# A change to a kernel

A Trainium2 kernel in raw Bass. Each change is traced through the code before it is run; then its result is given, and at the end why.

## The inputs

From the reference program:

~~~python
D_MODEL = 1024
BATCH = 1
SEQ = 512
DEPTH = 2
N_HEADS = 4
HEAD_DIM = D_MODEL // N_HEADS
BLOCK = 128
D_FF = 2816
N_EXPERTS = 8
TOP_K = 2
D_FF_EXPERT = D_FF // 4
PLE_DIM = 256
N_A = DEPTH // 2
N_B = DEPTH - N_A
N_DENSE = (DEPTH + 1) // 2
N_MOE = DEPTH // 2
DEEPNORM_ALPHA = (2.0 * DEPTH) ** 0.25
DEEPNORM_BETA = (8.0 * DEPTH) ** -0.25
FORGET_BIAS_INIT = 2.0
LN_EPS = 1e-5
kernel_name = "yoco_stickbreak_fox_moe_deepnorm"
_drawn_inputs = setup_inputs
def setup_inputs(seed: int = 0) -> dict:
    key = jax.random.key(seed)
    ks = jax.random.split(key, 20)
    d = D_MODEL
    f32 = jnp.float32
    sd = d ** -0.5
    beta = DEEPNORM_BETA
    nrm = lambda k, shape: jax.random.normal(k, shape, f32)
    x = nrm(ks[0], (BATCH, SEQ, d))
    p = nrm(ks[1], (DEPTH, BATCH, SEQ, PLE_DIM))
    qkv_col_scale = jnp.concatenate([jnp.ones((2 * d,), f32), jnp.full((d,), beta, f32)])
    a_w_qkv = nrm(ks[2], (N_A, d, 3 * d)) * sd * qkv_col_scale
    a_w_o = nrm(ks[3], (N_A, d, d)) * sd * beta
    kvf_col_scale = jnp.concatenate([jnp.ones((d,), f32), jnp.full((d,), beta, f32),
                                     jnp.ones((N_HEADS,), f32)])
    kvf_w = nrm(ks[4], (d, 2 * d + N_HEADS)) * sd * kvf_col_scale
    kvf_b_f = FORGET_BIAS_INIT + 0.1 * nrm(ks[5], (N_HEADS,))
    b_w_q = nrm(ks[6], (N_B, d, d)) * sd
    b_w_o = nrm(ks[7], (N_B, d, d)) * sd * beta
    ffn_w_gu = nrm(ks[8], (N_DENSE, d, 2 * D_FF)) * sd
    ffn_w_down = nrm(ks[9], (N_DENSE, D_FF, d)) * (D_FF ** -0.5) * beta
    moe_w_router = nrm(ks[10], (N_MOE, d, N_EXPERTS)) * sd
    moe_w_gu = nrm(ks[11], (N_MOE, N_EXPERTS, d, 2 * D_FF_EXPERT)) * sd
    moe_w_down = nrm(ks[12], (N_MOE, N_EXPERTS, D_FF_EXPERT, d)) * (D_FF_EXPERT ** -0.5) * beta
    ple_w_proj = nrm(ks[13], (DEPTH, PLE_DIM, d)) * (PLE_DIM ** -0.5) * beta
    ple_w_gate = nrm(ks[14], (DEPTH, d, d)) * sd
    ln_g = 1.0 + 0.02 * nrm(ks[15], (DEPTH, 2, d))
    ln_b = 0.02 * nrm(ks[16], (DEPTH, 2, d))
    return {"x": x, "p": p, "a_w_qkv": a_w_qkv, "a_w_o": a_w_o,
            "kvf_w": kvf_w, "kvf_b_f": kvf_b_f, "b_w_q": b_w_q, "b_w_o": b_w_o,
            "ffn_w_gu": ffn_w_gu, "ffn_w_down": ffn_w_down,
            "moe_w_router": moe_w_router, "moe_w_gu": moe_w_gu, "moe_w_down": moe_w_down,
            "ple_w_proj": ple_w_proj, "ple_w_gate": ple_w_gate,
            "ln_g": ln_g, "ln_b": ln_b}
def setup_inputs(seed=0):
    import zlib
    import numpy as np
    out = dict(_drawn_inputs(seed))
    spreads = {}
    factors = {'kvf_b_f': 64.0}
    for name, (base, spread) in spreads.items():
        noise = np.random.default_rng([zlib.crc32(name.encode()), seed]).standard_normal(out[name].shape)
        drawn = base * np.exp(spread * noise) if base else spread * noise
        out[name] = jnp.asarray(drawn.astype(out[name].dtype))
    for name, factor in factors.items():
        out[name] = (out[name] * factor).astype(out[name].dtype)
    return out
~~~

## The kernel

This version passes the check below. Parts that the changes do not touch are left out, as marked.

~~~python
from contextlib import ExitStack
import concourse.bass as bass
from concourse import mybir
F32 = mybir.dt.float32
R32 = mybir.dt.float32r
U32 = mybir.dt.uint32
I32 = mybir.dt.int32
ACT = mybir.ActivationFunctionType
ALU = mybir.AluOpType
AX = mybir.AxisListType
P = 128
SEQ = 512
D = 1024
KD = D // P
TT = SEQ // P
# ... lines 16 to 19 left out
KF = FF // P
NE = 8
FE = 704
FW = 512
FR = FE - FW
KE = -(-FE // P)
# ... lines 26 to 34 left out
RAW = 4
SPLIT = 2
DEEP = 4
CH = 1536
# ... lines 39 to 47 left out
BASE, SIZE, COUNT, NEXT_SIZE = {}, {}, {}, {}
# ... lines 49 to 60 left out
def by_tiles(eng, count, body):
    with eng.If(count < 2):
        body(1)
    with eng.Else():
        with eng.If(count < 3):
            body(2)
        with eng.Else():
            body(4)
def experts(nc, eng):
    return nc.Fori(0, NE, engines=[eng.engine], hint_back_edge=True, head_slot={eng.engine: 0})
# ... lines 71 to 74 left out
def low_count(e, c):
    return L0 + 12 * e + c + 1
def chunk_size(c):
    return (1536, 1536, 1024, 1536, 1536, 1024)[c] if c < 6 else 1536
def rest_bank(t, n):
# ... lines 80 to 85 stand in the diff
    return half * (2 if n <= 2 else 4) + t
def share(t, n):
    return 1 if t < n - 1 else TT - n + 1
DRAINED, _n = {}, 0
for _name in ("q0", "k0", "v0", "o0", "gu", "down", "proj0", "gate0", "q1", "k1", "v1", "o1", "proj1", "turn", "gate1"):
# ... lines 91 to 93 left out
for _name in ("q0", "k0", "gu", "q1", "k1"):
    OUT_HI[_name] = _n
    _n += COUNT[_name]
EARLY = ("q0", "o0", "gu", "gate0", "q1", "o1")
# ... lines 98 to 122 left out
def build(nc, x, p, a_w_qkv, a_w_o, kvf_w, kvf_b_f, b_w_q, b_w_o, ffn_w_gu, ffn_w_down,
          moe_w_router, moe_w_gu, moe_w_down, ple_w_proj, ple_w_gate, ln_g, ln_b, out):
    with ExitStack() as ctx:
        base = (nc.sbuf_base + 63) // 64 * 64
        place = [base]
        def at(name, shape, dt, offset):
            return nc.alloc_sbuf_tensor_at(name, shape, dt, offset=offset)
# ... lines 130 to 136 left out
        def sem(name):
            return ctx.enter_context(nc.semaphore(name))
        x_exact = sb("x_exact", [P, KD, SEQ])
        work0 = place[0]
        x_hi = sb("x_hi", [P, KD, SEQ], R32)
        x_lo = sb("x_lo", [P, KD, SEQ], R32)
        raw = [sb(f"raw{i}", [P, CH]) for i in range(RAW)]
        w_hi = [sb(f"w_hi{i}", [P, CH], R32) for i in range(SPLIT)]
        w_lo = [sb(f"w_lo{i}", [P, CH], R32) for i in range(SPLIT)]
# ... lines 146 to 190 left out
        tiles_f = [sb(f"tiles_f{i}", [P, NE + 1]) for i in range(2)]
        tiles_i = sb("tiles_i", [P, NE + 1], I32)
# ... lines 193 to 195 left out
        G = (place[0] + 63) // 64 * 64
        KB = 1024
# ... lines 198 to 214 left out
        he = at("he", [P, TT, KE * P], F32, G + 16 * KB)
        het_hi = at("het_hi", [P, KE, SEQ], R32, G + 28 * KB)
        het_lo = at("het_lo", [P, KE, SEQ], R32, G + 40 * KB)
        xg = at("xg", [P, TT, D], F32, G + 52 * KB)
        x_rows = at("x_rows", [P, TT, D], F32, G + 68 * KB)
        y_tok = [at(f"y_tok{t}", [P, D], F32, (y_mem if t < 2 else G + 8 * KB) + 4 * t * KB) for t in range(TT)]
# ... lines 221 to 226 left out
        store_i = at("store_i", [P, TT], I32, G + 92 * KB + 640)
# ... lines 228 to 230 left out
        tile_ids = at("tile_ids", [P, SLOT_TILES], F32, G + 43 * KB)
        spare = at("spare", [P, 1], F32, G + 43 * KB + 256)
        logits_e = at("logits_e", [NE, SEQ], F32, G + 94 * KB)
        place_c = at("place_c", [P, SLOT_TILES], F32, G + 93 * KB + 256)
        past = [at(f"past{i}", [P, SLOT_TILES], F32, G + 93 * KB + 512 + 256 * i) for i in range(2)]
        w_hi += [at(f"w_hi{i}", [P, CH], R32, G + (68 + 12 * (i - SPLIT)) * KB) for i in range(SPLIT, DEEP)]
        w_lo += [at(f"w_lo{i}", [P, CH], R32, G + (74 + 12 * (i - SPLIT)) * KB) for i in range(SPLIT, DEEP)]
        g_row = at("g_row", [P, D], F32, G + 52 * KB)
        b_row = at("b_row", [P, D], F32, G + 56 * KB)
        y_one = at("y_one", [P, TT, D], F32, G + 16 * KB)
        y_two = at("y_two", [P, TT, D], F32, G + 32 * KB)
        row_stats = at("row_stats", [P, 5, TT], F32, G + 92 * KB + 672)
        proj_tok = at("proj_tok", [P, TT, D], F32, G)
        x_mem = base
# ... lines 245 to 249 left out
        gate_hi = w_hi + [at(f"gate_hi{i}", [P, 2 * 512], R32, lo_mem + 4 * i * KB) for i in range(RAW)]
        gate_lo = w_lo + [at(f"gate_lo{i}", [P, 2 * 512], R32, raw_mem + 6 * i * KB) for i in range(RAW)]
# ... lines 252 to 264 left out
        WB = [(m + 1) * P for m in range(TT)]
        OB = [sum(WB[:m]) for m in range(TT)]
        bank = [ctx.enter_context(nc.psum_tensor(f"bank{i}", [P, 512], F32)) for i in range(8)]
        x_dram = nc.dram_tensor("x_dram", (SEQ, D), F32, kind="Internal").ap()
        y_dram = nc.dram_tensor("y_dram", (2 * SEQ + P, D), F32, kind="Internal").ap()
# ... lines 270 to 278 left out
        chunk_done = sem("chunk_done")
# ... lines 280 to 350 left out
        split_step = sem("split_step")
        one_hot = sem("one_hot")
        list_done = sem("list_done")
        list_step = sem("list_step")
# ... lines 355 to 360 stand in the diff
        xg_turned = sem("xg_turned")
        xg_hi_ready = sem("xg_hi_ready")
        xg_ready = sem("xg_ready")
        silu_ready = sem("silu_ready")
        he_ready = sem("he_ready")
        he_turned = sem("he_turned")
        het_hi_ready = sem("het_hi_ready")
        het_ready = sem("het_ready")
        banks_out = sem("banks_out")
        rows_stored = sem("rows_stored")
        y_stored = sem("y_stored")
        y_free = sem("y_free")
# ... lines 373 to 402 left out
        def _(sp_eng):
# ... lines 404 to 466 left out
            q0 = BASE["moe"] // RAW
# ... lines 468 to 474 left out
            with experts(nc, sp_eng) as e:
                for c in range(6):
# ... lines 477 to 479 left out
                    src = moe_w_gu[0][bass.ds(e, 1), k0 * P:(k0 + nk) * P, col:col + FW]
# ... lines 481 to 483 left out
                for c in (6, 7):
                    s, raw_at = c % SLOTS, flat(c % SLOTS, 4, 2 * FR)
                    src = moe_w_gu[0][bass.ds(e, 1), (c - 6) * 4 * P:(c - 5) * 4 * P, :]
# ... lines 487 to 491 left out
                for c in range(4):
                    full, r0, col = (3, 2)[c // 2], c // 2 * 3 * P, c % 2 * 512
                    raw_free(e, 8 + c)
                    src = moe_w_down[0][bass.ds(e, 1), r0:r0 + full * P, col:col + 512]
# ... lines 496 to 498 left out
                    if c >= 2:
                        src = moe_w_down[0][bass.ds(e, 1), (KE - 1) * P:FE, col:col + 512]
# ... lines 501 to 517 left out
            sp_eng.wait_ge(y_stored, 16 * TT * NE)
            for t in range(TT):
                if t == 2:
                    sp_eng.wait_ge(x3_turned, 2)
                sp_eng.dma_start(y_one[:, t, :], y_dram[t * P:(t + 1) * P, :]).then_inc(y_first_loaded[t], 16)
                sp_eng.dma_start(y_two[:, t, :], y_dram[SEQ + t * P:SEQ + (t + 1) * P, :]).then_inc(y_loaded[t], 16)
# ... lines 524 to 535 left out
        def _(pool):
# ... lines 537 to 548 left out
            for t, op, fill, mult, step in cuts:
                pool.affine_select(out=t[:, :], in_=t[:, :], pattern=[[step, P]], compare_op=op, fill=fill,
                                   base=0, channel_multiplier=mult).then_inc(built, 1)
# ... lines 552 to 565 left out
            first_count = pool.value_load(tiles_i[0:1, 0:1], min_val=1, max_val=TT)
            pool.wait_ge(list_ready, 1)
            pool.wait_ge(rows_stored, 16 * TT)
            def gather_rows(rows, count_e):
                def body(n):
                    for t in range(n):
                        pool.indirect_dma_start(
                            xg[:, t, :], None, x_dram,
                            bass.IndirectOffsetOnAxis(ap=rows[:, t:t + 1], axis=0)
                        ).then_inc(xg_loaded, 16 * share(t, n))
                by_tiles(pool, count_e, body)
            def gather(e, indexed_to):
                pool.tensor_copy(gather_i[:, :], token_i[:, bass.ds(TT * e, TT)]).then_inc(indexed, 1)
# ... lines 579 to 592 stand in the diff
            gather(1, 1)
            with nc.Fori(0, NE - 1, engines=[pool.engine], hint_back_edge=True, head_slot={pool.engine: 0}) as e:
                pool.wait_ge(xg_turned, TT * e + 2 * TT)
                gather(e + 2, 2 * e + 2)
                store_rows(e, 2 * e + 3)
                pool.wait_ge(y_stored, 16 * TT * e + 16 * TT)
                pool.nop().then_inc(y_free, 1)
            store_rows(NE - 1, 2 * NE)
            pool.wait_ge(y_stored, 16 * TT * NE)
            pool.nop().then_inc(y_free, 1)
        @block.tensor
        def _(pe):
            def mm3(o, s_hi, s_lo, m_hi, m_lo, start, stop):
                pe.matmul(o, s_hi, m_hi, start=start, stop=False, skip_group_check=True)
                pe.matmul(o, s_hi, m_lo, start=False, stop=False, skip_group_check=True)
                return pe.matmul(o, s_lo, m_hi, start=False, stop=stop, skip_group_check=True)
# ... lines 609 to 617 left out
            def tiles(name, m_hi, m_lo, ahead=0, slots=SPLIT, arriving=None, between={}, mixed_before=None):
                def step(q, i, j, last):
                    if arriving is not None and isinstance(i, int) and i == 0 and j < 2:
# ... lines 621 to 625 left out
                        for k in range(KD + LAG):
                            if k in (0, LAG):
                                weights(q, k // LAG)
                            if k < KD:
                                pe.wait_ge(turned_lo if name == "q0" else x_ready, arriving + k + 1)
                            for c, kk in ((0, k), (1, k - LAG)):
                                if 0 <= kk < KD:
# ... lines 633 to 635 left out
                                    if kk == KD - 1:
                                        mm.then_inc(chunk_done, 1)
# ... lines 638 to 654 left out
                    mm.then_inc(chunk_done, 1)
# ... lines 656 to 658 left out
            def value_chunk(l, c):
# ... lines 660 to 662 left out
                for t in range(TT):
                    for k in range(4):
                        w, kk = slice(k * 256, (k + 1) * 256), c % 2 * 4 + k
# ... lines 666 to 670 left out
                mm.then_inc(chunk_done, 1)
# ... lines 672 to 732 left out
            tiles("q0", x_hi, x_lo, arriving=0, between={3: turn_ln})
            tiles("k0", x_hi, x_lo, ahead=1)
            def scores_a(h):
                for g, n in enumerate(reversed(range(TT))):
# ... lines 737 to 745 left out
                    pe.matmul(bank[g][:, 0:P], turn_r[:, :], mask_r[:, :], start=False, stop=True,
                              skip_group_check=True).then_inc(z_done, 1)
# ... lines 748 to 790 left out
            def down_step(q, i, j, last):
# ... lines 792 to 794 left out
                for k in range(KF // 2):
                    w, kk = slice(k * P, (k + 1) * P), j % 2 * (KF // 2) + k
# ... lines 797 to 826 left out
            def scores_b(h):
                pe.wait_ge(sides_ready, h + 1)
                for m in range(TT):
# ... lines 830 to 839 left out
                    pe.matmul(bank[m][:, m * P:WB[m]], turn_r[:, :], mask_r[:, :],
                              start=False, stop=True, skip_group_check=True).then_inc(z2_done, 1)
# ... lines 842 to 892 left out
            for m in range(TT):
                mm = pe.matmul(bank[7][:, (m + 1) * NE:(TT + 1) * NE].rearrange("p (t e) -> p t e", e=NE), ones[:, :],
                               sel_any[:, m:m + 1, :].to_broadcast([P, TT - m, NE]), start=False, stop=m == TT - 1,
                               skip_group_check=True)
# ... lines 897 to 910 left out
            def count(e):
                return pe.value_load(tiles_i[0:1, bass.ds(e, 1)], min_val=1, max_val=TT)
# ... lines 913 to 920 left out
            def turn_x(e, count_e):
                def body(n):
                    pe.wait_ge(first_turned, e + 1)
                    pe.nop().then_inc(xg_turned, share(0, n))
                    for t in range(1, n):
                        if t >= 2:
                            pe.wait_ge(xg_ready, TT * e + t - 1)
# ... lines 928 to 954 stand in the diff
                    pe.wait_ge(he_ready, 8 * e + half * TT + t + 1)
                    for i, k in enumerate(range(KE)[hidden_tiles(half)]):
                        mm = pe.transpose(bank[hidden_bank(half, t, n)][:, i * P:(i + 1) * P],
                                          he[:, t, k * P:(k + 1) * P], ident[:, :])
                    mm.then_inc(he_turned, share(t, n))
            def expert(e):
                here, after = count(e), count(e + 1)
                def body(n):
                    for c in range(8):
                        expert_weights(e, c)
                        if c == 0:
                            pe.wait_ge(xg_ready, TT * e + TT)
                            pe.wait_ge(banks_out, 8 * e + (4 if n <= 2 else 8))
                        if c == 3:
                            pe.wait_ge(banks_out, 8 * e + 8)
# ... lines 970 to 976 stand in the diff
                    expert_weights(e, 8)
                    pe.wait_ge(het_ready, 8 * e + TT)
                    if n > 2:
                        pe.wait_ge(he_ready, 8 * e + 2 * TT)
                    for t in range(n):
                        mm = second_half(t, 0, n)
                    mm.then_inc(chunk_done, 1)
                    turn_hidden(e, 1, n)
                    if n <= 2:
# ... lines 986 to 988 left out
                        mm.then_inc(chunk_done, 1)
                    if n > 2:
                        pe.wait_ge(het_ready, 8 * e + 2 * TT)
                    turn_first(e + 1)
                    pe.wait_ge(het_ready, 8 * e + 2 * TT)
                    turn_x(e + 1, after)
                    for c in range(2 if n <= 2 else 1, 4):
# ... lines 996 to 1000 left out
                        mm.then_inc(chunk_done, 1)
                by_tiles(pe, here, body)
            pe.wait_ge(list_ready, 1)
            def turn_all(n):
                for t in range(n):
# ... lines 1006 to 1010 left out
                    if t == 0:
                        mm.then_inc(first_turned, 1)
                        pe.wait_ge(first_turned, 1)
                        pe.nop().then_inc(xg_turned, share(0, n))
                    else:
                        mm.then_inc(xg_turned, share(t, n))
# ... lines 1017 to 1020 left out
            pe.wait_ge(banks_out, 8 + 8 * NE)
# ... lines 1022 to 1049 left out
        def _(act):
            def split_hi(q, j, n, last64=None):
                act.wait_ge(raw_loaded[j], 16 * (q + 1))
                if not isinstance(q, int) or 4 * q + j >= SPLIT:
                    act.wait_ge(chunk_done, 4 * q + j - 1)
                if last64 is None:
                    act.copy(w_hi[j % 2][:, 0:n], raw[j][:, 0:n]).then_inc(hi_ready, 1)
                else:
                    act.wait_ge(last_loaded[j // 2], last64)
                    act.copy(w_hi[j % 2][:, 0:1024], raw[j][:, 0:1024])
                    act.copy(w_hi[j % 2][0:FE_LAST, 1024:1536], raw[j][0:FE_LAST, 1024:1536]).then_inc(hi_ready, 1)
# ... lines 1061 to 1194 left out
            tiles_hi("q0", q_hi, SCALE)
# ... lines 1196 to 1232 left out
            def gu_step(q, i, j, last):
# ... lines 1234 to 1241 left out
                act.wait_ge(chunk_done, 4 * q + j + 1)
                act.activation(h_tmp[j // 2][:, :], bank[j - 1][:, :], ACT.Silu).then_inc(gated, 1)
                act.wait_ge(hidden, m + 1)
                act.copy(h_hi[:, m, :], h_tmp[j // 2][:, :]).then_inc(out_hi, 2)
# ... lines 1246 to 1263 left out
            def turned_b(h, m):
                act.wait_ge(w_turned, TT * h + m + 1)
                src = bank[m][:, 0:WB[m]].rearrange("p (n t) -> p n t", t=P)
                act.copy(wt[:, 0:m + 1, DT * h, m * P:(m + 1) * P], src).then_inc(wt_hi_ready, 1)
# ... lines 1268 to 1284 left out
            def rows_out(j):
                act.wait_ge(chunk_done, BASE["proj1"] + j + 1)
# ... lines 1287 to 1292 left out
            for t in range(TT):
                act.wait_ge(rows_turned, t + 1)
                act.copy(x_rows[:, t, 0:512], bank[ROW_BANKS[t]][:, :])
                act.copy(x_rows[:, t, 512:1024], bank[ROW_BANKS[t] + 1][:, :]).then_inc(rows_copied, 1)
# ... lines 1297 to 1307 left out
            q0 = BASE["moe"] // RAW
            act.wait_ge(tiles_ready, 1)
            def count(e):
                return act.value_load(tiles_i[0:1, bass.ds(e, 1)], min_val=1, max_val=TT)
            def x_high(e, count_e):
                def body(n):
                    for t in range(n):
                        if t:
# ... lines 1316 to 1324 stand in the diff
                e, c = (e, c) if c < 12 else (e + 1, c - 12)
                j, s = c % DEEP, ring[c % SLOTS]
                act.wait_ge(raw_loaded[c % SLOTS], 16 * slot_loads(e, c))
                act.wait_ge(chunk_done, L0 + 12 * e + c + 1 - DEEP)
                if c in (10, 11):
                    act.wait_ge(last_loaded[c - 10], 16 * e + 16)
                if c in (6, 7):
                    act.wait_ge(rest_loaded[c - 6], 16 * e + 16)
                n = chunk_size(c)
                act.copy(w_hi[j][:, 0:n], s[:, 0:n]).then_inc(hi_ready, 1)
# ... lines 1335 to 1357 stand in the diff
            def second_product(e, count_e):
                def body(n):
                    for c in range(2, 4):
                        deep_hi(e, 8 + c + DEEP - 1)
                        act.wait_ge(chunk_done, 4 * q0 + 12 * e + 8 + c + 1)
# ... lines 1363 to 1370 stand in the diff
                by_tiles(act, count_e, body)
            act.wait_ge(rows_stored, 16 * TT)
            act.wait_ge(chunk_done, 4 * q0)
            deep_hi(0, 1)
            act.activation(x_back[0][:, :], x_rows[:, 0, :], ACT.Copy, scale=ALPHA).then_inc(x_scaled, 1)
            x_high(0, count(0))
            act.wait_ge(x_scaled, 1)
            deep_hi(0, 2)
            act.nop().then_inc(banks_out, 8)
            act.wait_ge(padded, 1)
            act.preload_act_table_set("silu_and_others")
            with experts(nc, act) as e:
                here, after = count(e), count(e + 1)
# ... lines 1384 to 1386 left out
            def gate_high(c):
                s, n = c if c < SLOTS else c - RAW, SIZE["gate1"]
                act.wait_ge(raw_loaded[s], 16 * ((L0 // RAW if s < RAW else 0) + 12 // SLOTS * NE + (1 if c < SLOTS else 2)))
                if c == RAW - 1:
                    act.wait_ge(chunk_done, BASE["gate1"])
                else:
                    act.wait_ge(xg_ready, TT * NE + TT)
                act.copy(gate_hi[c][:, 0:n], ring[s][:, 0:n]).then_inc(hi_ready, 1)
# ... lines 1395 to 1438 left out
        def _(dve):
            def minus(dst, a, b):
                return dve.tensor_tensor(dst, a, b, ALU.subtract)
            def split_lo(q, j, n, last64=False):
                dve.wait_ge(hi_ready, 4 * q + j + 1)
                if last64:
                    minus(w_lo[j % 2][:, 0:1024], raw[j][:, 0:1024], w_hi[j % 2][:, 0:1024].bitcast(F32))
                    minus(w_lo[j % 2][0:FE_LAST, 1024:1536], raw[j][0:FE_LAST, 1024:1536],
                          w_hi[j % 2][0:FE_LAST, 1024:1536].bitcast(F32)).then_inc(lo_ready, 1)
                else:
                    minus(w_lo[j % 2][:, 0:n], raw[j][:, 0:n], w_hi[j % 2][:, 0:n].bitcast(F32)).then_inc(lo_ready, 1)
# ... lines 1450 to 1461 left out
            def low(dst, psum, hi, scale=1.0):
                return dve.scalar_tensor_tensor(out=dst, in0=psum, scalar=scale, in1=hi.bitcast(F32),
                                                op0=ALU.mult, op1=ALU.subtract)
# ... lines 1465 to 1605 left out
            tiles_lo("q0", q_hi, q_lo, SCALE, between={3: copy_ln})
# ... lines 1607 to 1684 left out
            def sides():
# ... lines 1686 to 1692 left out
                low(t_side[32:64, :], c[32:64, :], t_side[32:64, :]).then_inc(side_step, 1)
# ... lines 1694 to 1702 left out
            def weights_b(h, m):
# ... lines 1704 to 1708 left out
                dve.tensor_scalar(z, z, row_inv[:, m:m + 1], None, ALU.mult).then_inc(w_ready, 1)
            def turned_b(h, m):
                dve.wait_ge(wt_hi_ready, TT * h + m + 1)
                src = bank[m][:, 0:WB[m]].rearrange("p (n t) -> p n t", t=P)
                t = slice(m * P, (m + 1) * P)
                low(wt[:, 0:m + 1, DT * h + 1, t], src, wt[:, 0:m + 1, DT * h, t]).then_inc(wt_ready, 1)
# ... lines 1715 to 1756 left out
            dve.tensor_tensor(sel_any[:, 0:TT, :], sel[:, 0, :, :], sel[:, 1, :, :], ALU.add).then_inc(route_step, 1)
            dve.wait_ge(ranked, 1)
            for t in range(TT):
                op = dve.tensor_tensor(slot_all[:, t, :], bank[7][:, t * NE:(t + 1) * NE], lane_slots[:, :], ALU.add)
            op.then_inc(slot_step, 1)
            counts = bank[7][:, TT * NE:(TT + 1) * NE]
            for b in tiles_f:
                dve.memset(b[:, NE:], 1.0)
            dve.tensor_scalar(tiles_f[0][:, 0:NE], counts, float(P), 1.0, ALU.is_gt, ALU.add).then_inc(slot_step, 1)
# ... lines 1766 to 1772 stand in the diff
                dve.tensor_reduce(slot_f[:, c, :], sel[:, c, :, :], AX.X, ALU.add)
            dve.scalar_tensor_tensor(out=tiles_f[0][:, 0:NE], in0=counts, scalar=3.0 * P, in1=tiles_f[1][:, 0:NE],
                                     op0=ALU.is_gt, op1=ALU.add).then_inc(slot_step, 1)
            dve.wait_ge(slot_step, 4)
            dve.tensor_copy(slot_i[:, :, :], slot_f[:, :, :]).then_inc(slots_ready, 1)
            dve.tensor_copy(tiles_i[:, :], tiles_f[0][:, :]).then_inc(tiles_ready, 1)
# ... lines 1779 to 1786 left out
            dve.scalar_tensor_tensor(out=place_d[:, :, :], in0=place_f[:, :, :], scalar=-2.0 * SEQ, in1=part_f[0][:, :, :],
                                     op0=ALU.add, op1=ALU.subtract).then_inc(split_step, 1)
            dve.wait_ge(split_step, 3)
            dve.wait_ge(built, BUILT + 3)
            for c in range(2):
                for t in range(TT):
                    dve.tensor_scalar(tile_hot[:, c, t, :], tile_ids[:, :], part_f[1][:, c, t:t + 1], place_d[:, c, t:t + 1],
                                      ALU.is_equal, ALU.mult)
                    dve.tensor_scalar(lane_hot[:, c, t, :], lane_ids[:, :], part_f[0][:, c, t:t + 1], None, ALU.is_equal
                                      ).then_inc(one_hot, 1)
            def read_list():
                dve.wait_ge(list_done, 1)
                dve.tensor_scalar(place_c[:, :], bank[6][:, 0:SLOT_TILES], spare[:, 0:1], None, ALU.add).then_inc(list_step, 1)
                dve.wait_ge(list_step, 1)
                dve.tensor_copy(place_i[:, :], place_c[:, :])
                for i in range(2):
                    op = dve.tensor_scalar(past[i][:, :], place_c[:, :], float(SEQ * (i + 1)), -float(SEQ), ALU.is_ge, ALU.mult)
                op.then_inc(list_step, 1)
                dve.wait_ge(list_step, 2)
                dve.tensor_tensor(past[0][:, :], past[0][:, :], past[1][:, :], ALU.add).then_inc(list_step, 1)
                dve.wait_ge(list_step, 3)
                dve.tensor_tensor(token_i[:, :], past[0][:, :], place_c[:, :], ALU.add).then_inc(list_ready, 1)
# ... lines 1809 to 1811 left out
            dve.tensor_scalar(g_sum[:, :], g_exp[:, :], 1.0, None, ALU.add).then_inc(gate_step, 1)
            dve.wait_ge(gate_step, 1)
            dve.reciprocal(g_one[:, :], g_sum[:, :]).then_inc(gate_step, 1)
            dve.wait_ge(gate_step, 2)
            dve.tensor_tensor(g_two[:, :], g_exp[:, :], g_one[:, :], ALU.mult).then_inc(gate_step, 1)
            ahead("proj1", q_proj, 3, True)
# ... lines 1818 to 1823 stand in the diff
                return dve.value_load(tiles_i[0:1, bass.ds(e, 1)], min_val=1, max_val=TT)
            def x_low(e, count_e):
                def body(n):
                    for t in range(n):
# ... lines 1828 to 1835 stand in the diff
                e, c = (e, c) if c < 12 else (e + 1, c - 12)
                j, s = c % DEEP, ring[c % SLOTS]
                dve.wait_ge(hi_ready, L0 + 12 * e + c + 1)
                n = chunk_size(c)
                minus(w_lo[j][:, 0:n], s[:, 0:n], w_hi[j][:, 0:n].bitcast(F32)).then_inc(lo_ready, 1)
            def turned_lo_parts(e, half, n):
                for t in range(n):
# ... lines 1843 to 1865 stand in the diff
            deep_lo(0, 1)
            x_low(0, count(0))
            deep_lo(0, 2)
            with experts(nc, dve) as e:
                here, after = count(e), count(e + 1)
# ... lines 1871 to 1880 left out
            def combine(t):
                dve.wait_ge(y_first_loaded[t], 16)
                dve.wait_ge(x_scaled, t + 1)
                dve.scalar_tensor_tensor(out=y_one[:, t, :], in0=y_one[:, t, :], scalar=g_one[:, t:t + 1],
                                         in1=x_back[t][:, :], op0=ALU.mult, op1=ALU.add).then_inc(first_added, 1)
                dve.wait_ge(first_added, t + 1)
                dve.wait_ge(y_loaded[t], 16)
                dve.scalar_tensor_tensor(out=y_two[:, t, :], in0=y_two[:, t, :], scalar=g_two[:, t:t + 1],
                                         in1=y_one[:, t, :], op0=ALU.mult, op1=ALU.add, accum_out=row_stats[:, 0, t:t + 1]
# ... lines 1890 to 1893 left out
            def gain(t):
                dve.wait_ge(centre_ready, t + 1)
                dve.scalar_tensor_tensor(out=y_one[:, t, :], in0=y_two[:, t, :], scalar=row_stats[:, 1, t:t + 1],
                                         in1=g_row[:, :], op0=ALU.add, op1=ALU.mult).then_inc(gained, 1)
            def finish_norm(t):
# ... lines 1899 to 1902 left out
                for h in range(2):
                    f = slice(h * 512, (h + 1) * 512)
                    dve.scalar_tensor_tensor(out=y_two[:, t, f], in0=y_one[:, t, f], scalar=row_stats[:, 4, t:t + 1],
                                             in1=b_row[:, f], op0=ALU.mult, op1=ALU.add).then_inc(x3_ready, 1)
# ... lines 1907 to 1911 left out
            def output(t):
                for h in range(2):
                    f = slice(h * 512, (h + 1) * 512)
                    dve.wait_ge(sig_ready, 2 * t + h + 1)
                    dve.tensor_tensor(y_one[:, t, f], x_back[t][:, f], proj_tok[:, t, f], ALU.mult).then_inc(gate_scaled, 1)
                    dve.wait_ge(gate_scaled, 2 * t + h + 1)
                    dve.tensor_tensor(y_one[:, t, f], y_one[:, t, f], y_two[:, t, f], ALU.add).then_inc(out_ready, 1)
# ... lines 1919 to 1959 left out
~~~

## The check

Each version is built for the chip and then run in the instruction-level simulator with its race detector on. The run must end, and the outputs must be finite and agree with the reference within bounds. A version can fail by a data race, a semaphore race, a deadlock, NaN or inf, wrong values, a read of memory that it has not written, or a refusal by the build. The simulator fills memory that was never written with NaN and refuses most reads of bytes that still belong to an earlier tile.

## Change 1, to the kernel above

~~~diff
--- before.py
+++ after.py
@@ -80,6 +80,9 @@
     return 2 + t if n <= 2 else t
 def hidden_bank(half, t, n):
     return 6 + t if half == 0 and n <= 2 else 4 + t
+HALF = P // 2
+def packed(t, n):
+    return n == 2 and t == 1
 def hidden_tiles(half):
     return slice(0, FW // P) if half == 0 else slice(FW // P, KE)
 def out_bank(half, t, n):
@@ -355,6 +358,9 @@
         list_ready = sem("list_ready")
         indexed = sem("indexed")
         padded = sem("padded")
+        packed_moved = sem("packed_moved")
+        packed_sum = sem("packed_sum")
+        y_added = sem("y_added")
         rest_loaded = [sem(f"rest_loaded{i}") for i in range(2)]
         xg_loaded = sem("xg_loaded")
         first_turned = sem("first_turned")
@@ -579,14 +585,25 @@
                 pool.wait_ge(indexed, indexed_to)
                 gather_rows(gather_i, pool.value_load(tiles_i[0:1, bass.ds(e, 1)], min_val=1, max_val=TT))
             def store_rows(e, indexed_to):
+                def add_halves(n):
+                    if n == 2:
+                        y = y_tok[1][0:HALF, :]
+                        pool.tensor_tensor(y, y, y_tok[2][0:HALF, :], ALU.add).then_inc(y_added, 1)
+                    else:
+                        pool.nop().then_inc(y_added, 1)
                 def store(n):
                     for t in range(n):
-                        pool.indirect_dma_start(y_dram, bass.IndirectOffsetOnAxis(ap=store_i[:, t:t + 1], axis=0),
-                                                y_tok[t][:, :], None).then_inc(y_stored, 16 * share(t, n))
+                        r = HALF if packed(t, n) else P
+                        pool.indirect_dma_start(y_dram, bass.IndirectOffsetOnAxis(ap=store_i[0:r, t:t + 1], axis=0),
+                                                y_tok[t][0:r, :], None).then_inc(y_stored, 16 * share(t, n))
+                def count():
+                    return pool.value_load(tiles_i[0:1, bass.ds(e, 1)], min_val=1, max_val=TT)
+                pool.wait_ge(banks_out, 8 * e + 16)
+                by_tiles(pool, count(), add_halves)
+                pool.wait_ge(y_added, e + 1)
                 pool.tensor_copy(store_i[:, :], place_i[:, bass.ds(TT * e, TT)]).then_inc(indexed, 1)
                 pool.wait_ge(indexed, indexed_to)
-                pool.wait_ge(banks_out, 8 * e + 16)
-                by_tiles(pool, pool.value_load(tiles_i[0:1, bass.ds(e, 1)], min_val=1, max_val=TT), store)
+                by_tiles(pool, count(), store)
             pool.nop().then_inc(y_free, 1)
             gather_rows(token_i, first_count)
             pool.wait_ge(xg_turned, TT)
@@ -928,27 +945,33 @@
                         turn_tile(t).then_inc(xg_turned, share(t, n))
                 by_tiles(pe, count_e, body)
             q0 = BASE["moe"] // RAW
-            def wide_columns(t, c):
+            def packed_mm(o, s_both, m_hi, m_lo, start, stop):
+                pe.matmul(o, s_both, m_hi, start=start, stop=False, skip_group_check=True)
+                return pe.matmul(o, s_both, m_lo, start=False, stop=stop, skip_group_check=True)
+            def x_columns(o, t, n, kk, c, w):
+                m_hi, m_lo = w_hi[c % DEEP][:, w], w_lo[c % DEEP][:, w]
+                if packed(t, n):
+                    return packed_mm(o, x_hi[:, kk, P:2 * P], m_hi, m_lo, kk == 0, kk == KD - 1)
+                return mm3(o, x_hi[:, kk, t * P:(t + 1) * P], x_lo[:, kk, t * P:(t + 1) * P], m_hi, m_lo,
+                           kk == 0, kk == KD - 1)
+            def wide_columns(t, c, n):
                 for k in range((3, 3, 2)[c % 3]):
-                    w, kk = slice(k * FW, (k + 1) * FW), c % 3 * 3 + k
-                    mm = mm3(bank[c // 3 * 4 + t][:, :], x_hi[:, kk, t * P:(t + 1) * P],
-                             x_lo[:, kk, t * P:(t + 1) * P], w_hi[c % DEEP][:, w], w_lo[c % DEEP][:, w],
-                             kk == 0, kk == KD - 1)
+                    mm = x_columns(bank[c // 3 * 4 + t][:, :], t, n, c % 3 * 3 + k, c, slice(k * FW, (k + 1) * FW))
                 return mm
             def rest_columns(t, c, n):
                 for k in range(4):
-                    w, kk = slice(k * 2 * FR, (k + 1) * 2 * FR), (c - 6) * 4 + k
-                    mm = mm3(bank[rest_bank(t, n)][:, 0:2 * FR], x_hi[:, kk, t * P:(t + 1) * P],
-                             x_lo[:, kk, t * P:(t + 1) * P], w_hi[c % DEEP][:, w], w_lo[c % DEEP][:, w],
-                             kk == 0, kk == KD - 1)
+                    mm = x_columns(bank[rest_bank(t, n)][:, 0:2 * FR], t, n, (c - 6) * 4 + k, c,
+                                   slice(k * 2 * FR, (k + 1) * 2 * FR))
                 return mm
             def second_half(t, c, n):
                 for k in range(3):
                     kk = c // 2 * 3 + k
-                    w = slice(k * 512, (k + 1) * 512)
-                    mm = mm3(bank[out_bank(c % 2, t, n)][:, :], het_hi[:, kk, t * P:(t + 1) * P],
-                             het_lo[:, kk, t * P:(t + 1) * P], w_hi[c][:, w], w_lo[c][:, w],
-                             kk == 0, kk == KE - 1)
+                    o, m_hi, m_lo = bank[out_bank(c % 2, t, n)][:, :], w_hi[c][:, k * 512:(k + 1) * 512], w_lo[c][:, k * 512:(k + 1) * 512]
+                    if packed(t, n):
+                        mm = packed_mm(o, het_hi[:, kk, P:2 * P], m_hi, m_lo, kk == 0, kk == KE - 1)
+                    else:
+                        mm = mm3(o, het_hi[:, kk, t * P:(t + 1) * P], het_lo[:, kk, t * P:(t + 1) * P], m_hi, m_lo,
+                                 kk == 0, kk == KE - 1)
                 return mm
             def turn_hidden(e, half, n):
                 for t in range(n):
@@ -970,7 +993,7 @@
                         if c == 6 and n > 2:
                             pe.wait_ge(silu_ready, 8 * e + TT)
                         for t in range(n):
-                            mm = wide_columns(t, c) if c < 6 else rest_columns(t, c, n)
+                            mm = wide_columns(t, c, n) if c < 6 else rest_columns(t, c, n)
                         mm.then_inc(chunk_done, 1)
                         if c == 6:
                             turn_hidden(e, 0, n)
@@ -1316,9 +1339,10 @@
                             act.wait_ge(xg_turned, TT * e + t + 1)
                         else:
                             act.wait_ge(first_turned, e + 1)
+                        w = HALF if packed(t, n) else P
                         for b in range(2):
-                            op = act.copy(x_hi[:, 4 * b:4 * b + 4, t * P:(t + 1) * P],
-                                                bank[6 - t % 2 * 2 + b][:, :].rearrange("p (k t) -> p k t", t=P))
+                            op = act.copy(x_hi[:, 4 * b:4 * b + 4, t * P:t * P + w],
+                                          bank[6 - t % 2 * 2 + b][:, :].rearrange("p (k t) -> p k t", t=P)[:, :, 0:w])
                         op.then_inc(xg_hi_ready, share(t, n))
                 by_tiles(act, count_e, body)
             def deep_hi(e, c):
@@ -1335,23 +1359,39 @@
             def hidden_hi(e, half, n):
                 for t in range(n):
                     act.wait_ge(he_turned, 8 * e + half * TT + t + 1)
-                    ks = hidden_tiles(half)
-                    act.copy(het_hi[:, ks, t * P:(t + 1) * P],
-                             bank[hidden_bank(half, t, n)][:, 0:len(range(KE)[ks]) * P].rearrange("p (k t) -> p k t", t=P)
-                             ).then_inc(het_hi_ready, share(t, n))
+                    ks, w = hidden_tiles(half), HALF if packed(t, n) else P
+                    src = bank[hidden_bank(half, t, n)][:, 0:len(range(KE)[ks]) * P].rearrange("p (k t) -> p k t", t=P)
+                    act.copy(het_hi[:, ks, t * P:t * P + w], src[:, :, 0:w]).then_inc(het_hi_ready, share(t, n))
             def until_turned(e, count_e):
                 def body(n):
                     for c in range(10):
                         deep_hi(e, c + DEEP - 1)
                         if c == 2:
                             act.wait_ge(chunk_done, 4 * q0 + 12 * e + 3)
+                            if n == 2:
+                                act.copy(he[0:HALF, 2, 0:FW], bank[1][HALF:P, :]).then_inc(packed_moved, 1)
+                            else:
+                                act.nop().then_inc(packed_moved, 3)
                             for t in range(n):
-                                act.activation(he[:, t, 0:FW], bank[t][:, :], ACT.Silu).then_inc(silu_ready, share(t, n))
+                                if packed(t, n):
+                                    act.wait_ge(packed_sum, 3 * e + 1)
+                                    act.activation(he[0:HALF, 1, 0:FW], he[0:HALF, 1, 0:FW], ACT.Silu).then_inc(silu_ready, share(t, n))
+                                else:
+                                    act.activation(he[:, t, 0:FW], bank[t][:, :], ACT.Silu).then_inc(silu_ready, share(t, n))
+                        if c == 5 and n == 2:
+                            act.wait_ge(chunk_done, 4 * q0 + 12 * e + 6)
+                            act.copy(he[0:HALF, 3, 0:FW], bank[5][HALF:P, :]).then_inc(packed_moved, 1)
                         if c == 7:
                             act.wait_ge(chunk_done, 4 * q0 + 12 * e + 8)
+                            if n == 2:
+                                act.copy(he[0:HALF, 2, 0:2 * FR], bank[3][HALF:P, 0:2 * FR]).then_inc(packed_moved, 1)
                             for t in range(n):
-                                act.activation(he[:, t, FW:FE], bank[rest_bank(t, n)][:, 0:FR], ACT.Silu
-                                               ).then_inc(silu_ready, share(t, n))
+                                if packed(t, n):
+                                    act.wait_ge(packed_sum, 3 * e + 3)
+                                    act.activation(he[0:HALF, 1, FW:FE], he[0:HALF, 2, 0:FR], ACT.Silu).then_inc(silu_ready, share(t, n))
+                                else:
+                                    act.activation(he[:, t, FW:FE], bank[rest_bank(t, n)][:, 0:FR], ACT.Silu
+                                                   ).then_inc(silu_ready, share(t, n))
                         if c in (6, 8):
                             hidden_hi(e, c // 8, n)
                 by_tiles(act, count_e, body)
@@ -1363,8 +1403,12 @@
                         if c == 2:
                             act.wait_ge(y_free, e + 1)
                         for t in range(n):
-                            act.copy(y_tok[t][:, c % 2 * 512:(c % 2 + 1) * 512],
-                                     bank[out_bank(c % 2, t, n)][:, :]).then_inc(banks_out, share(t, n))
+                            f, b = slice(c % 2 * 512, (c % 2 + 1) * 512), bank[out_bank(c % 2, t, n)]
+                            if packed(t, n):
+                                act.copy(y_tok[1][0:HALF, f], b[0:HALF, :])
+                                act.copy(y_tok[2][0:HALF, f], b[HALF:P, :]).then_inc(banks_out, share(t, n))
+                            else:
+                                act.copy(y_tok[t][:, f], b[:, :]).then_inc(banks_out, share(t, n))
                     if n > 2:
                         act.wait_ge(y_free, e + 2)
                         act.copy(settled[:, :], eps[:, :])
@@ -1766,7 +1810,7 @@
             dve.wait_ge(slot_step, 2)
             for c in range(2):
                 dve.tensor_tensor(sel[:, c, :, :], sel[:, c, :, :], slot_all[:, :, :], ALU.mult)
-            dve.scalar_tensor_tensor(out=tiles_f[1][:, 0:NE], in0=counts, scalar=2.0 * P, in1=tiles_f[0][:, 0:NE],
+            dve.scalar_tensor_tensor(out=tiles_f[1][:, 0:NE], in0=counts, scalar=1.5 * P, in1=tiles_f[0][:, 0:NE],
                                      op0=ALU.is_gt, op1=ALU.add).then_inc(slot_step, 1)
             dve.wait_ge(slot_step, 3)
             for c in range(2):
@@ -1818,6 +1862,7 @@
             q0 = BASE["moe"] // RAW
             for t in range(TT):
                 dve.memset(he[:, t, FE:], 0.0)
+            dve.memset(he[HALF:P, 1, 0:FE], 0.0)
             dve.wait_ge(rows_copied, TT)
             dve.memset(ring[5][FE_LAST:, chunk_size(5):], 0.0).then_inc(padded, 1)
             def count(e):
@@ -1828,8 +1873,11 @@
                         dve.wait_ge(xg_hi_ready, TT * e + t + 1)
                         for b in range(2):
                             k, s = slice(4 * b, 4 * b + 4), slice(t * P, (t + 1) * P)
-                            op = low(x_lo[:, k, s], bank[6 - t % 2 * 2 + b][:, :].rearrange("p (k t) -> p k t", t=P),
-                                     x_hi[:, k, s])
+                            src = bank[6 - t % 2 * 2 + b][:, :].rearrange("p (k t) -> p k t", t=P)
+                            if packed(t, n):
+                                op = low(x_hi[:, k, P + HALF:2 * P], src[:, :, 0:HALF], x_hi[:, k, P:P + HALF])
+                            else:
+                                op = low(x_lo[:, k, s], src, x_hi[:, k, s])
                         op.then_inc(xg_ready, share(t, n))
                 by_tiles(dve, count_e, body)
             def deep_lo(e, c):
@@ -1843,23 +1891,47 @@
                     k, s = hidden_tiles(half), slice(t * P, (t + 1) * P)
                     dve.wait_ge(het_hi_ready, 8 * e + half * TT + t + 1)
                     src = bank[hidden_bank(half, t, n)][:, 0:len(range(KE)[k]) * P].rearrange("p (k t) -> p k t", t=P)
-                    low(het_lo[:, k, s], src, het_hi[:, k, s]).then_inc(het_ready, share(t, n))
+                    if packed(t, n):
+                        op = low(het_hi[:, k, P + HALF:2 * P], src[:, :, 0:HALF], het_hi[:, k, P:P + HALF])
+                    else:
+                        op = low(het_lo[:, k, s], src, het_hi[:, k, s])
+                    op.then_inc(het_ready, share(t, n))
             def until_turned(e, count_e):
                 def body(n):
                     for c in range(9):
                         deep_lo(e, c + DEEP - 1)
+                        if c == 2:
+                            if n == 2:
+                                dve.wait_ge(packed_moved, 3 * e + 1)
+                                dve.tensor_tensor(he[0:HALF, 1, 0:FW], he[0:HALF, 2, 0:FW], bank[1][0:HALF, :], ALU.add
+                                                  ).then_inc(packed_sum, 1)
+                            else:
+                                dve.nop().then_inc(packed_sum, 3)
                         if c == 5:
                             dve.wait_ge(chunk_done, 4 * q0 + 12 * e + 6)
                             for t in range(n):
-                                o = he[:, t, 0:FW]
+                                if packed(t, n):
+                                    o, up = he[0:HALF, 1, 0:FW], he[0:HALF, 3, 0:FW]
+                                    dve.wait_ge(packed_moved, 3 * e + 2)
+                                    dve.tensor_tensor(up, up, bank[5][0:HALF, :], ALU.add).then_inc(packed_sum, 1)
+                                    dve.wait_ge(packed_sum, 3 * e + 2)
+                                else:
+                                    o, up = he[:, t, 0:FW], bank[4 + t][:, :]
                                 dve.wait_ge(silu_ready, 8 * e + t + 1)
-                                dve.tensor_tensor(o, o, bank[4 + t][:, :], ALU.mult).then_inc(he_ready, share(t, n))
+                                dve.tensor_tensor(o, o, up, ALU.mult).then_inc(he_ready, share(t, n))
                         if c == 7:
                             dve.wait_ge(chunk_done, 4 * q0 + 12 * e + 8)
+                            if n == 2:
+                                both = he[0:HALF, 2, 0:2 * FR]
+                                dve.wait_ge(packed_moved, 3 * e + 3)
+                                dve.tensor_tensor(both, both, bank[3][0:HALF, 0:2 * FR], ALU.add).then_inc(packed_sum, 1)
                             for t in range(n):
-                                o = he[:, t, FW:FE]
+                                if packed(t, n):
+                                    o, up = he[0:HALF, 1, FW:FE], he[0:HALF, 2, FR:2 * FR]
+                                else:
+                                    o, up = he[:, t, FW:FE], bank[rest_bank(t, n)][:, FR:2 * FR]
                                 dve.wait_ge(silu_ready, 8 * e + TT + t + 1)
-                                dve.tensor_tensor(o, o, bank[rest_bank(t, n)][:, FR:2 * FR], ALU.mult).then_inc(he_ready, share(t, n))
+                                dve.tensor_tensor(o, o, up, ALU.mult).then_inc(he_ready, share(t, n))
                         if c in (6, 8):
                             turned_lo_parts(e, c // 8, n)
                 by_tiles(dve, count_e, body)
~~~

### Trace

1. The diff, hunk by hunk.
 - `HALF = 64`; `packed(t, n)` is true only for n = 2, t = 1.
 - Three semaphores are added: `packed_moved`, `packed_sum`, `y_added`.
 - Pool `store_rows` gains an add of `y_tok[2][0:64]` into `y_tok[1][0:64]` and stores 64 rows of tile 1. The `banks_out` wait moves earlier.
 - PE: the packed tile uses `x_hi[:, kk, 128:256]` or `het_hi[:, kk, 128:256]` as one stationary operand with two matmuls.
 - ACT `x_high` and `hidden_hi` write only 64 columns for it. `until_turned` copies the upper halves of banks 1, 5 and 3 into `he[0:64, 2 or 3]`.
 - ACT `second_product` writes `y_tok[1][0:64]` and `y_tok[2][0:64]`.
 - DVE: the threshold becomes 1.5·P, `he[64:128, 1, 0:704]` is cleared, low parts go to columns 192:256, and adds and products use the moved halves.

2. Tile counts. `tiles_f[0]` = 1 + (count > 128), `tiles_f[1]` adds (count > 192), and the last line adds (count > 384). Count 192 gives 2, so tile 1 holds at most 64 rows. Count 193 gives 3, and `by_tiles` takes `body(4)`. Slots stay at `TT * e` + tile, so the layout is unchanged and 64 stored rows are enough.

3. Packed arithmetic. Columns 128:192 hold hi and 192:256 hold lo. Output rows 0:64 are hi·(m_hi + m_lo), rows 64:128 are lo·(m_hi + m_lo). Their sum is the product, including lo·lo. `start` is kk == 0 on the first matmul, which clears the bits of all four quadrants because the output has 128 rows. Values close.

4. Is the low part written before PE reads it? ACT writes 128:192 and increments `xg_hi_ready`; DVE waits `TT * e + t + 1`, writes 192:256, and increments `xg_ready`; PE waits `TT * e + TT`. For tile 1 of 2 the share is 3, so the total is 4. The next expert's ACT write waits on `first_turned` or `xg_turned`, raised by PE after its earlier matmuls. The hidden tile follows the same path through `het_hi_ready` and `het_ready`. Closed.

5. `packed_moved` and `packed_sum`, expert 0 with n = 2. ACT at c == 2 copies bank 1 upper, moved = 1. DVE waits 1 and adds bank 1 lower, sum = 1. ACT waits 1 and applies Silu. At c == 5 ACT copies bank 5 upper, moved = 2; DVE adds, sum = 2, and waits for it before the product. At c == 7 ACT copies bank 3 upper, moved = 3; DVE adds, sum = 3; ACT waits 3. Other counts add 3 by `nop`. Could such a `nop` overtake the preceding expert's last increment? ACT already waited `packed_sum` 3e+3, which follows moved 3e+3. DVE's `silu_ready` wait for tile 1 follows ACT's wait on sum 3e+3. No overtaking.

6. Does the handshake block? ACT at c == 2 has run `deep_hi(e, 5)`, needing chunk_done 12e+2, then waits for 12e+3. DVE at c == 2 needs hi 5 for `deep_lo`, already issued. At c == 5 both are past chunk 8's split, which needs chunk_done 12e+5. At c == 7 it is chunk 10, needing 12e+7. PE needs none of the new semaphores directly. No cycle.

7. Banks. While ACT reads bank 1 upper, DVE waits for `packed_moved`; bank 5 and bank 3 likewise. While DVE reads bank 1 lower, ACT is on bank 0. At c == 7 ACT reads bank 2 while DVE reads bank 3, since `rest_bank(t, 2)` is 2 + t. The Trainium skill's PSUM page makes collisions a matter of bank × quadrant, and these differ. GpSimd touches only SBUF in its new add.

8. `he` scratch. `he[0:64, 2]` is overwritten at c == 7 after ACT waited on `packed_sum` 3e+1, DVE's last read of its former contents. DVE reads `he[0:64, 2, 64+...]` as the up part after `silu_ready` for tile 1, which follows sum 3e+3. The clear of `he[64:128, 1]` gives the transpose finite rows. Closed.

9. Addresses of the newly used `y_tok[2]`. Its offset is (G + 8 KB) + 8 KB = G + 16 KB, 4 KB long: G+16 to G+20 KB. `he` is at G + 16 KB with 6·128·4 = 3 KB per tile: tile 0 at 16 to 19 KB, tile 1 at 19 to 22 KB. So `y_tok[2]` overlays `he` tile 0 and the first 1 KB of tile 1. For n = 2 this buffer was unused before; now partitions 0:64 are written and read. `y_tok[0]` and `y_tok[1]` lie at `y_mem`.

10. Is the write of `y_tok[2]` safe against the current expert's `he`? It happens at c = 2, 3 of `second_product`, after chunk_done 4·q0+12e+11. PE ran `turn_hidden(e, 1, n)` before that chunk, and matmuls complete in order. Safe. The padding of `he` tile 0 (columns 704:768) gets overwritten by finite data; it meets weight rows that `memset(ring[5][FE_LAST:, ...], 0.0)` clears, so it adds zero.

11. Is Pool's read of `y_tok[2]` ordered before the next expert's `he` writes? Pool: `pool.wait_ge(banks_out, 8 * e + 16)`, then `pool.tensor_tensor(y, y, y_tok[2][0:HALF, :], ALU.add)`, then `y_added`, waited on only by Pool. ACT in expert e+1: `act.wait_ge(chunk_done, 4 * q0 + 12 * e + 3)` with e+1, then `act.activation(he[:, t, 0:FW], bank[t][:, :], ACT.Silu)` for t = 0, writing G+16 to G+18 KB on all partitions. The guard that protects this overlay is `if n > 2: act.wait_ge(y_free, e + 2)`; it does not run for n = 2.

12. Does another chain carry it? For e = 0, n = 2: ACT's last banks_out brings it to 16. `y_free` e+1 was met by earlier stores, and the next `y_free` wait, value 2, is at c == 2 of expert 1's `second_product`, long after expert 1's `he` writes. PE in expert 1 waits on `xg_ready` 8, filled from gather(1), issued before the Pool loop, and on `banks_out`, raised by ACT. Pool's iteration 0 does gather(2) before `store_rows(0)`, so even expert 2's rows precede the add. The first gather after it is gather(3), which PE uses at the end of expert 2. `y_stored` on SP is waited only after the loop, in printed lines. Middle trip e = 3: add(3) follows gather(5) and precedes gather(6), with expert 4's `he` write free. For e = 7 no next expert writes `he`, and the `y_one` loads wait on all of `y_stored`.

13. Does an n = 2 expert occur? There are 512·2 = 1024 assignments over 8 experts, mean 128. Unless perfectly balanced some expert exceeds 128, and a count in 129..192 among experts 0..6 is very likely. Some SP and ACT lines (501 to 517, 1384 to 1386) are left out, but they are unchanged, and `y_added` has no waiter outside Pool.

14. Other places. The Pool add has two fp32 SBUF inputs on partitions 0:64, waits on its own completion before the store, and `y_tok[2]` was written over both halves by `banks_out` 8e+16. Reuse by the next `second_product` waits on `y_free`. These close.

15. Forecast: arithmetic, handshakes and banks hold. The missing order is between Pool's read of `y_tok[2]` for an n = 2 expert and ACT's write of `he` tile 0 for the next expert, over the same bytes. In time the add would probably finish first, leaving values right, but nothing orders it, and the race detector is on. A data race is forecast.

Verdict before the run: it fails with a data race (chance of passing: 10 in 100).

### Result

The version failed with a data race.

~~~text
RaceCondition: Single-core race (core 0)
WRITE(he_131) without proper synchronization with prior op READ(y_tok2_138) which is Pool instruction #37, but this WRITE is only synchronized with Pool instructions through #32.
Prior Instruction I-889 :  PL TensorTensor out=[dt.float32@y_tok1_137_set:[[1024, 64], [1, 1024]]] in=[dt.float32@y_tok1_137_set:[[1024, 64], [1, 1024]], dt.float32@y_tok2_138_set:[[1024, 64], [1, 1024]]] op=AluOpType.add  update:S[y_added]++1
Current Instruction I-7386 : ACT Activation out=[dt.float32@he_131_set:[[3072, 128], [1, 512]]] in=[dt.float32@bank0_set:[[512, 128], [1, 512]], 0, 1, 0] func=ActivationFunctionType.Silu  update:S[silu_ready]+=4
~~~

## Trying a fix

Steps 11 and 12 found this fault. The message's I-889, Pool #37, is the `y_tok[2]` read that updates `y_added`; I-7386 is ACT's tile 0 Silu into `he`, ordered only after Pool through #32. Its `silu_ready` +4 shows a one-tile next expert. ACT must wait for `y_added` at `e + 1`.

~~~diff
--- before.py
+++ after.py
@@ -1410,6 +1410,9 @@
                             else:
                                 act.copy(y_tok[t][:, f], b[:, :]).then_inc(banks_out, share(t, n))
+                    if n == 2:
+                        act.wait_ge(y_added, e + 1)
                     if n > 2:
                         act.wait_ge(y_free, e + 2)
+                    if n > 1:
                         act.copy(settled[:, :], eps[:, :])
                 by_tiles(act, count_e, body)
~~~

The wait puts Pool's add before every `he` write of the next expert, DVE's included through the handshakes. Before it ACT has raised `banks_out` to 8e+16, and PE has turned the rows that Pool's gather needs, so no cycle should form. Pool's next `y_added` increment follows its own wait on the counted ones. The `settled` copy repeats the existing branch. Remaining risk: another race that this one hid, or values at the new threshold. Chance of passing: 84 in 100.

The patched version passed the check.

The run confirms that the added `y_added` wait removes the race and brings no deadlock or wrong values in the simulator; it was not run on a chip. The patch cures the fault and keeps the packed tile. It gives up an overlap: after an n == 2 expert, ACT cannot go on with the next expert's weight splits from chunk 3 until Pool's add is done; `deep_hi` has already issued those of chunks 0 to 2. A wait in the next expert at `c == 2`, placed before the update of `packed_moved`, would order the same bytes later; placed after it, DVE's sum into `he[0:HALF, 1, 0:FW]`, whose first 1 KB also lies in `y_tok[2]`, would stay unordered. That was not run. No run tested the `settled` hunk alone.

## Why change 1 failed

The rule, from the code, is that ACT may reuse these bytes only after Pool has finished with `y_tok[2]`. In the passing kernel only n > 2 used that buffer, followed by `act.wait_ge(y_free, e + 2)`, so experts with fewer tiles needed no such wait.

The Trainium skill's overview calls unsynchronised access by independent engines a real hazard. A late add on a chip could read Silu values; this has not been run, and the three chunks of the next expert that PE must finish before ACT's write probably make it rare.

The trace in hindsight. The forecast was right, by the real cause. Steps 9, 11 and 12 decided it, and the addresses, the 12e+3 wait, `y_free` 2 and gather(3), used at the end of expert 2, hold when recounted. One detail of step 8 is false: the up part is `he[0:HALF, 2, FR:2 * FR]`, and `FR` is 704 - 512 = 192, so it starts at column 192, not 64; the ordering argued there is unaffected. In step 12, for e = 0 the wait for `y_free` 1 is met by the `pool.nop()` before the first gather, not by earlier stores; the conclusion stands. Step 10 claims more than the printed lines show: the `memset` clears rows of `ring[5]` alone, while chunks 10 and 11 both have the short last rows and lie in two slots. No printed line clears those rows in the other slot; the passing run supports that the values stay within bounds. Step 13 rested on likely routing and step 15 on a guess about timing; the result settles that an expert with n == 2 occurs and that the unseen lines 1384 to 1386 do not order this pair. The patched version passed with the missing wait added.

To carry over. When a change makes a branch use an overlaid buffer that only another branch used before, check that the reuse wait, here `act.wait_ge(y_free, e + 2)` under `if n > 2`, or an equivalent one, also runs in the new branch, and follow the next iteration's first write to those bytes.
